# A change to a kernel

A Trainium2 kernel in raw Bass. Each change is traced through the code before it is run; then its result is given, and at the end why.

## The inputs

From the reference program:

~~~python
D_MODEL = 1024
BATCH = 1
SEQ = 256
DEPTH = 1
HEAD_DIM = 64
GRID_W = 64
NA_HEADS = 8
NA_KH_MAX = 8
NA_KW = 16
NA_QCB = NA_KW
NA_SPAN = 2 * NA_KW
SW_HEADS = 8
SW_KV_HEADS = 2
SW_WINDOW = 128
SW_BLOCK = 128
T5_BUCKETS = 32
T5_MAX_DIST = 128
FFN_HIDDEN = -(-8 * D_MODEL // (3 * 256)) * 256
A_W = NA_HEADS * HEAD_DIM
B_QW = SW_HEADS * HEAD_DIM
B_KVW = SW_KV_HEADS * HEAD_DIM
IN_WIDTHS = [A_W, A_W, A_W, B_QW, B_KVW, B_KVW, D_MODEL, D_MODEL]
IN_WIDTH = sum(IN_WIDTHS)
IN_SPLITS = list(np.cumsum(IN_WIDTHS)[:-1])
RMS_EPS = 1e-6
NEG_INF = -1e30
CHUNK = 64
MIX_WIDTH = D_MODEL
RET_WIDTH = MIX_WIDTH // 2
RWKV_WIDTH = MIX_WIDTH - RET_WIDTH
RET_HEADS = 4
RET_HEAD_DIM = RET_WIDTH // RET_HEADS
RWKV_HEAD_DIM = 64
RWKV_HEADS = RWKV_WIDTH // RWKV_HEAD_DIM
DECAY_LORA = 64
AAA_LORA = 64
GATE_LORA = 128
RWKV_COLS = 3 * RWKV_WIDTH + DECAY_LORA + AAA_LORA + GATE_LORA
IN_COLS = 4 * RET_WIDTH + RWKV_COLS
N_GROUPS = 4
EXPERTS_PER_GROUP = 8
TOP_K = 2
def setup_inputs(seed=0):
    out = dict(first_inputs(seed))
    for name, value in second_inputs(seed + 1).items():
        if name != "x":
            out[name + "_2"] = value
    return out
def setup_inputs(seed=0):
    import zlib
    import numpy as np
    out = dict(_drawn_inputs(seed))
    spreads = {}
    factors = {'q_norm_a': 3.502,
     'k_norm_a': 3.23,
     'q_norm_b': 4.144,
     'k_norm_b': 4.974,
     'sink_b': 6.514,
     't5_table': 3.097,
     'ret_gn_gain_2': 3.738,
     'rwkv_k_k_2': 3.939,
     'rwkv_gn_gain_2': 7.001,
     'norm2_gain_2': 2.877,
     'b_route_group_2': 8.0,
     'b_route_expert_2': 3.577,
     'final_norm_gain_2': 2.852}
    for name, (base, spread) in spreads.items():
        noise = np.random.default_rng([zlib.crc32(name.encode()), seed]).standard_normal(out[name].shape)
        drawn = base * np.exp(spread * noise) if base else spread * noise
        out[name] = __import__('jax').numpy.asarray(drawn.astype(out[name].dtype))
    for name, factor in factors.items():
        out[name] = (out[name] * factor).astype(out[name].dtype)
    return out
~~~

## The kernel

This version passes the check below. Parts that the changes do not touch are left out, as marked.

~~~python
from contextlib import ExitStack
import numpy as np
import concourse.bass as bass
from concourse import mybir
F32 = mybir.dt.float32
F32R = mybir.dt.float32r
I32 = mybir.dt.int32
ALU = mybir.AluOpType
ACT = mybir.ActivationFunctionType
AX = mybir.AxisListType.X
P = 128
T = 256
NT = T // P
D = 1024
# ... lines 15 to 17 left out
EPS = 1e-6
# ... lines 19 to 27 left out
RET_H, RET_D = 4, 128
# ... lines 29 to 33 left out
E = 32
EG = 4
CAP = 32
NG = E // EG
# ... lines 38 to 42 left out
QUAD = 2 * SLOT
NQ = 4
B0 = NSLOT * SLOT
def layout(*fields, base=0):
    at, out = base, {}
# ... lines 48 to 57 left out
LE = layout(("G", 256), ("Gw", 256), ("sg", 512), ("h", 512), ("GT", 256), ("gap", 256))
# ... lines 59 to 78 left out
ROWS = layout(("sink", 8), ("brt", 36), ("ret_gn", 512), ("rw_gn", 512))
def constants():
# ... lines 81 to 106 left out
    half = RET_D // 2
# ... lines 108 to 120 left out
def t5_one_hot():
    rel = np.arange(-(T - 1), T + 1)
    half, exact = 16, 8
# ... lines 124 to 275 left out
def build(nc, A, out):
# ... lines 277 to 284 left out
    MB = [b for b in range(8) if b not in last]
    MB += last
    with ExitStack() as ctx:
        def sb(name, shape, dt=F32):
            return ctx.enter_context(nc.sbuf_tensor(name, shape, dt))
        def sem(name):
            return ctx.enter_context(nc.semaphore(name))
# ... lines 292 to 301 left out
        xn = sb("xn", [P, NT, D])
# ... lines 303 to 311 left out
        st = sb("st", [P, 256])
        rt = sb("rt", [P, 1024])
        cnt = sb("cnt", [P, 2], I32)
        gain3 = sb("gain3", [P, DK])
        psum = ctx.enter_context(nc.psum_tensor("psum", [P, 8, 512], F32))
# ... lines 317 to 348 left out
        eps_col = st[:, 176:179]
# ... lines 350 to 383 left out
        S = [xn[:, c // 2, 512 + 256 * (c % 2):768 + 256 * (c % 2)].rearrange("p (i v) -> p i v", v=64) for c in range(NCH)]
        centred = piece(LM["gap"][0], P)
        PC = sb("PC", [P, 4, NCH])
        quad = [piece(QUAD * n, EG, 4 * 512) for n in range(NQ)]
        quad = [[q[:, j] for j in range(EG)] for q in quad]
# ... lines 389 to 395 left out
        GT = area(LE, "GT", NT, P, of=spent)
        sg, hh = (spent[:, LE[n][0]:LE[n][1]] for n in ("sg", "h"))
        hhT = area(LE, "sg", 4, P, of=spent)
        final_gain = rows[:, ROWS["ret_gn"][0]:ROWS["ret_gn"][0] + D]
        dd = featL[:, 4:8, :].rearrange("p a b -> p (a b)").rearrange("p (n c) -> p n c", n=2)
        SPLIT = {2: (featL[:, 4:8, :].rearrange("p a b -> p (a b)"), spent[:, LE["sg"][0]:LE["h"][1]]),
                 3: (final_gain, late[:], spent[:, LE["GT"][0]:LE["gap"][1]])}
        def held(at, j, lo):
            if at < NQ + 2:
                return quad[at][j][:, lo:lo + 512]
# ... lines 406 to 419 left out
        e2, gp, w1, w2 = (rt[:, 598 + 2 * n:600 + 2 * n] for n in range(4))
# ... lines 421 to 431 left out
        down0_filled = sem("down0_filled")
# ... lines 433 to 443 left out
        dve_step = sem("dve_step")
        act_step = sem("act_step")
        rms_ready = sem("rms_ready")
# ... lines 447 to 476 left out
        count_ready = sem("count_ready")
        quad_in = [[sem(f"quad_in{n}_{k}") for k in range(4)] for n in range(NQ + 1)]
        quad_in.append([sem("x_place_in")])
        quad_in.append({j: sem(f"split_place_in{j}") for j in SPLIT})
        pieces_read = sem("pieces_read")
        onehot_ready = sem("onehot_ready")
        shares_ready = sem("shares_ready")
        at_copied = sem("at_copied")
        u_first = sem("u_first")
        y_first = sem("y_first")
        centre_ready = sem("centre_ready")
        merge_ready = sem("merge_ready")
        oh1_ready = sem("oh1_ready")
        gathered = sem("gathered")
        xg_ready = sem("xg_ready")
        silu_ready = sem("silu_ready")
# ... lines 493 to 499 stand in the diff
        d1_ready = sem("d1_ready")
        scattered = sem("scattered")
        shifted = sem("shifted")
        factor_ready = sem("factor_ready")
        out_ready = sem("out_ready")
        out_done = sem("out_done")
        rpb = A["rpb"]
        RPB = rpb.shape[1]
        rpb_copies = nc.dram_tensor("rpb_copies", (8, GRID_W, RPB), F32, kind="Internal").ap()
# ... lines 509 to 512 left out
        def unit(name, *parts):
            uname[name] = len(units)
            units.append(parts)
# ... lines 516 to 520 left out
        unit(("br", 0), (0, 4, D, kxn(A["w_branch_a"], 0, D)))
        unit(("br", 1), (0, 4, D, kxn(A["w_branch_b"], 0, D)))
# ... lines 523 to 527 left out
        for u in range(-(-FFK // 4)):
            kn = min(4, FFK - 4 * u)
            unit(("down", u), (0, kn, D, A["w_down"][512 * u:512 * u + kn * P, :].rearrange("(k p) n -> p k n", p=P)))
# ... lines 531 to 538 left out
        for n, parts in enumerate(units):
            loads_so_far[n % NSLOT] += 16 * len(parts)
            unit_level.append(loads_so_far[n % NSLOT])
# ... lines 542 to 556 left out
        last_fill[("down", 5)] = ("down", 1, 1)
# ... lines 558 to 563 left out
        def chunk(name, c, view, hi, last):
            chunk_of[name, c] = len(chunks)
            chunks.append((name, view, hi))
            chunk_last.append(last)
# ... lines 568 to 588 left out
        for n in range(FFK // 2):
            chunk(("down", n // 2), n % 2, lambda of, n=n: wview(("down", n // 2), 0, of)[:, 2 * (n % 2):2 * (n % 2) + 2, :],
                  ring[(FFK + n) % 4],
                  ("down", 1, 1) if n == FFK // 2 - 1 else None)
# ... lines 593 to 601 left out
        before, taken = [], {}
        for g, (_, _, hi) in enumerate(chunks):
            before.append(taken.get(hi))
# ... lines 605 to 633 left out
        def bank(*key):
            return psum[:, index[key] % 8, :]
# ... lines 636 to 638 left out
            def link(self, ins):
                ins.then_inc(self.sem, 1)
                self.n += 1
                self.eng.wait_ge(self.sem, self.n)
# ... lines 643 to 649 left out
        moe_w = {"gate": A["w_gate_2"], "up": A["w_up_2"], "down": A["w_down_2"]}
        QUADS_PER_GROUP = 6
        ALLQ = NG * QUADS_PER_GROUP
        PLACES = (2, 3, 1, 0)
        ONCE = (2, 1, 2, 2)
        FIRST = [(*PLACES, NQ, NQ + 1)] * 2 + [(PLACES[0], NQ + 2, *PLACES[1:], NQ)] * 2
        def once(r, pair, q, j):
            return isinstance(r, int) and isinstance(pair, int) and pair * 12 + q < NQ + ONCE[j]
        def quad_place(r, pair, q, j):
            if not isinstance(r, int):
                return PLACES[q % NQ]
            if once(r, pair, q, j):
# ... lines 662 to 667 stand in the diff
            return [quad[at][j][:, 512 * n:512 * n + 512] for n in range(4)] if (at, j) in SPACED else [quad[at][j]]
        def quad_level(r, pair, q, j):
            more = 16 * (len(first_parts(quad_place(r, pair, q, j), j)) - 1)
            if not isinstance(r, int):
                less = 16 if q % NQ >= NQ - ONCE[j] else 0
                return r * (12 * 16) + pair * (3 * 16) + (q // NQ + 1) * 16 - less + more
            if once(r, pair, q, j):
                return 16 + more
            return pair * (3 * 16) + ((q - ONCE[j]) // NQ + 1) * 16 + more
# ... lines 677 to 681 left out
        def _(sp):
            for t in range(NT):
                nc.sync.dma_start(x[:, t, :], A["x"][t * P:(t + 1) * P, :]).then_inc(x_in[t], 16)
            for n, parts in enumerate(units):
                if n >= NSLOT:
                    old = names[n - NSLOT]
                    if old in last_fill:
                        wait_filled(sp, *last_fill[old])
                    else:
                        sp.wait_ge(down_read, 2 * old[1] + 2)
                if n == 0:
                    off, k, w, src = parts[0]
                    for h in range(2):
                        cols_ = slice(w // 2 * h, w // 2 * (h + 1))
                        nc.sync.dma_start(piece(off, k, w)[:, :, cols_], src[:, :, cols_]).then_inc((first_in, slot_in[0])[h], 16)
# ... lines 697 to 699 left out
            def load_quad(r, pair, q, read=None, pieces=range(4)):
                gp, q6 = q // QUADS_PER_GROUP, q % QUADS_PER_GROUP
                kind, half = ("gate", "up", "down")[q6 // 2], q6 % 2
                e0 = pair * (2 * EG) + gp * EG
                w = moe_w[kind][e0:e0 + EG] if isinstance(e0, int) else moe_w[kind][bass.ds(e0, EG)]
                w = w.rearrange("j (p k) n -> p j (k n)", p=P)
                for j in pieces:
                    assert not once(r, pair, q, j)
                    if once(r, pair, q - NQ, j):
                        sp.wait_ge(pieces_read, 4 * FIRST[j].index(quad_place(r, pair, q, j)) + (j + 1))
                    elif read is not None:
                        sp.wait_ge(pieces_read, read + (j + 1))
                    at = quad_place(r, pair, q, j)
                    nc.sync.dma_start(quad[at][j], w[:, j, 2048 * half:2048 * half + 2048]).then_inc(quad_in[at][j], 16)
            def first_load(at, j, *steps, lo=0, hi=4):
                q = FIRST[j].index(at)
                w = moe_w[("gate", "up", "down")[q // 2]][j].rearrange("(p k) n -> p (k n)", p=P)
                col = 2048 * (q % 2)
                for n, part in enumerate(first_parts(at, j)):
                    if lo <= n < hi:
                        if steps:
                            wait_filled(sp, *steps[n])
                        nc.sync.dma_start(part, w[:, col:col + part.shape[1]]).then_inc(quad_in[at][j], 16)
                    col += part.shape[1]
            def moe_stream(r, first):
                if first:
                    inv = lambda *names: [("inv", *name) for name in names]
                    wait_filled(sp, "ro", NT - 1)
                    first_load(2, 0, ("natl", "K", 1), ("natl", "V", 1), ("vraw", 1), *inv(("P2", 1)))
                    first_load(2, 1, *inv(("P2T", 1), ("X1", 1), ("P4", 1), ("P4T", 1)))
                    wait_emptied(sp, "mat", "Aak", 1)
                    first_load(NQ, 0, *inv(("T16T", 0), ("Z1", 0), ("Z1", 1), ("X4", 1)))
                    first_load(3, 3, ("mat", "Arb", 1), *inv(("Z2", 0), ("Z2", 1)), ("mT", 0, 0))
                    sp.wait_ge(mixed_ready, 1)
                    first_load(2, 2, ("Q", 0), ("Q", 1), ("gn", 0), ("gn", 1))
                    first_load(NQ, 1, *inv(("TT", 0), ("TT", 1)), ("WT", 0), ("WT", 1))
                    first_load(3, 2, ("mat", "Ark", 1), ("St", 1), ("U", 2, 1), ("mT", 1, 0))
                    sp.wait_ge(mixed_ready, NT)
                    wait_filled(sp, "U", NCH - 1, 1)
                    first_load(2, 3)
                    wait_filled(sp, "Y", 1, 1)
                    first_load(3, 0)
                    first_load(3, 1)
                    sp.wait_ge(mixed_ready, 2 * NT)
                    first_load(NQ, 2)
                    first_load(1, 2)
                    first_load(NQ + 2, 3, hi=2)
                    wait_filled(sp, "wo2", 0, 1)
# ... lines 748 to 750 left out
                    wait_filled(sp, "wo2", 1, 0)
                    first_load(1, 3)
                    first_load(0, 0)
                    wait_filled(sp, "wo2", 1, 1)
                    first_load(NQ + 2, 2)
                    first_load(NQ + 2, 3, lo=2)
                    first_load(0, 1)
                    first_load(0, 2)
                    wait_filled(sp, "logit", NT - 1)
                    first_load(NQ, 3)
                    sp.wait_ge(xn_ready, 2 * NT)
                    sp.wait_ge(scattered, 2 * NT)
                    first_load(NQ + 1, 0)
                    load_quad(0, 0, NQ + 1, pieces=(1,))
# ... lines 765 to 773 stand in the diff
                        load_quad(r, 0, q)
                    with sp.Fori(0, NG // 2 - 1) as pair:
                        for q in range(NQ, 12 + NQ):
                            load_quad(r, pair + q // 12, q % 12, r * (4 * ALLQ) + pair * 48 + 4 * (q - NQ))
                    for q in range(NQ, 12):
                        load_quad(r, NG // 2 - 1, q, r * (4 * ALLQ) + 4 * (ALLQ - 12 + q - NQ))
            moe_stream(0, True)
            sp.wait_ge(count_ready, 1)
            most = sp.value_load(cnt[0:1, 0:1], min_val=0, max_val=T)
            with sp.If(most > CAP):
                with sp.Fori(1, ROUNDS) as r:
                    with sp.If(most > r * CAP):
# ... lines 786 to 792 stand in the diff
        @block.gpsimd
        def _(pool):
            lo = COLS["norm3"][0]
            for a in range(8):
                nc.gpsimd.dma_start(gain3[16 * a:16 * a + 16, :],
                                    A["cols"][:, lo + a:lo + a + 1].rearrange("(b k) a -> b (k a)", k=DK),
                                    allow_slow_non_contiguous=True).then_inc(gain3_in, 16)
            pool.wait_ge(rpb_copied, 16)
            for h in range(8):
                for half in range(2):
                    src = bass.AP(tensor=rpb_copies.tensor, offset=h * GRID_W * RPB + (5 - half) * 31 + 15,
                                  ap=[[RPB - 1, GRID_W], [31, 6], [1, GRID_W]])
                    nc.gpsimd.dma_start(biasA[64 * half:64 * half + 64, h], src).then_inc(biasA_in, 16)
# ... lines 806 to 809 left out
            def link(ins):
                ins.then_inc(share_step, 1)
                steps[0] += 1
                pool.wait_ge(share_step, steps[0])
# ... lines 814 to 817 left out
            link(ptt(oh1, oh1, bc(w1, E), ALU.mult))
            link(ptt(oh2, oh2, bc(w2, E), ALU.mult))
            ptt(comb, oh1, oh2, ALU.add).then_inc(comb_ready, 1)
            pool.wait_ge(pieces_read, 8)
            nc.gpsimd.dma_start(final_gain, A["final_gain"].to_broadcast([P, D])).then_inc(gain_in, 16)
        @block.tensor
        def _(pe):
            begun = set()
            def begin(*key):
# ... lines 827 to 831 left out
                return psum[:, n % 8, :]
            def end(ins):
                ins.then_inc(filled, 1)
            mm, tr = nc.tensor.matmul, nc.tensor.transpose
            def mm_halves(o, lhs, rhs, start, stop):
                for r in (slice(0, 64), slice(64, 128)):
                    ins = mm(o[r], lhs[:, r], rhs, start=start, stop=stop, skip_group_check=True)
# ... lines 839 to 845 left out
            def norm_T():
                for t in range(NT):
                    for h in range(2):
                        transposes(("nt", 0, t, h), [xn[:, t, (4 * h + k) * P:(4 * h + k + 1) * P] for k in range(4)],
# ... lines 850 to 856 left out
            def spread(n):
                b = begin("rb", n)
                pe.wait_ge(diag_ready, n)
                end(mm(b[:, 0:T], con("ones"), diag.rearrange("p t q -> p (t q)"), start=True, stop=True))
            def mm3(o, lhs, rhs, start, stop):
                mm(o, lhs[0], rhs[0], start=start, stop=False, skip_group_check=True)
                mm(o, lhs[0], rhs[1], start=False, stop=False, skip_group_check=True)
                return mm(o, lhs[1], rhs[0], start=False, stop=stop, skip_group_check=True)
# ... lines 865 to 1033 left out
            for c in RW_ORDER:
# ... lines 1035 to 1040 left out
                if c == 0:
                    b = begin("ss")
                    pe.wait_ge(kk2_ready, 1)
                    for f in range(4):
                        ins = mm(b[32 * f:32 * f + 32, 0:T], con("same")[:, 0:P:4], kk2[:, f, :], start=True, stop=True,
                                 skip_group_check=True)
# ... lines 1047 to 1239 left out
            def u_state(banks, c):
# ... lines 1241 to 1243 left out
                for i in range(4):
                    for par in range(2):
                        r = head_rows(par)
                        ins = mm(banks[par][head_rows(c % 2), 64 * i:64 * i + 64], WT[r, i, CH * c:CH * c + CH], S[c][r, i, :],
                                 start=False, stop=True, skip_group_check=True)
# ... lines 1249 to 1325 left out
            ybank = {(t, n): psum[:, MB[2 * t + n], :] for t in range(NT) for n in range(2)}
            wait_emptied(pe, "logit", 1)
            def busy(n):
                for _ in range(n):
                    mm(psum[:, MB[4], 0:P], ident, ident, start=True, stop=True)
            for t in range(NT):
                for n in range(2):
                    ins = mm(ybank[t, n], ident, x[:, t, 512 * n:512 * n + 512], start=True, stop=False, skip_group_check=True)
                    ins.then_inc(scattered, 1)
            b = begin("rank")
            pe.wait_ge(route_ready, 1)
            mm_halves(b[:, 0:E], con("before"), selr[:, 0, :], True, True)
            mm_halves(b[:, E:2 * E], con("ones"), selr[:, 0, :], True, False)
            end(mm_halves(b[:, E:2 * E], con("before"), selr[:, 1, :], False, True))
            b = begin("count")
            for t in range(NT):
                ins = mm_halves(b[:, 0:E], con("ones"), selr[:, t, :], t == 0, t == NT - 1)
# ... lines 1343 to 1349 stand in the diff
                def expert_ready(q, j):
                    pe.wait_ge(quad_in[place(q, j)][j], quad_level(r, pair, q, j))
                def gather(step):
                    bank_, ks = GATHERS[step]
                    b = psum[:, MB[bank_], :].rearrange("p (k s) -> p k s", k=4)
                    for k in ks:
                        for t in range(NT):
                            ins = mm(b[:, k - ks[0], :], xn[:, t, k * P:(k + 1) * P],
                                     G[:, t].rearrange("p e s -> p (e s)"), start=t == 0, stop=t == NT - 1)
# ... lines 1359 to 1362 left out
                for m in range(2):
                    for half in range(2):
                        if m == 0 and half == 1:
                            if isinstance(n, int) and n == 0:
                                wait_emptied(pe, "count")
                            gather(2)
                        q = 6 * gp + 2 * m + half
                        for k in range(4):
                            if m == 0 and (half, k) in GATHERED_AT:
                                pe.wait_ge(xg_ready, 3 * n + GATHERED_AT.index((half, k)) + 1)
                            for j in range(EG):
                                if k == 0:
                                    expert_ready(q, j)
                                ins = mm(psum[32 * j:32 * j + 32, MB[4 + m], :], xg[:, 4 * half + k, 32 * j:32 * j + 32],
                                         held(place(q, j), j, 512 * k), start=half == 0 and k == 0,
                                         stop=half == 1 and k == 3, skip_group_check=True)
                                if k == 3:
                                    ins.then_inc(pieces_read, 1)
                pe.wait_ge(shares_ready, n + 1)
                b = psum[:, MB[6], 0:2 * P].rearrange("p (t q) -> p t q", t=NT)
# ... lines 1383 to 1386 left out
                b = psum[:, MB[7], :].rearrange("p (k s) -> p k s", k=4)
# ... lines 1388 to 1391 left out
                def down(q, j, k, half):
                    at_ = 1024 * (k % 2) + 512 * half
                    return mm(psum[32 * j:32 * j + 32, MB[4 + half], :], hhT[:, k, 32 * j:32 * j + 32],
                              held(place(q, j), j, at_), start=k == 0, stop=k == 3, skip_group_check=True)
                q = 6 * gp + 4
                for k in range(2):
                    for half in range(2):
                        for j in range(EG):
                            if k == 0 and half == 0:
                                expert_ready(q, j)
                            ins = down(q, j, k, half)
# ... lines 1403 to 1408 stand in the diff
                            if k == 2 and half == 0:
                                expert_ready(q, j)
                            ins = down(q, j, k, half)
                            if k == 3 and half == 1:
                                ins.then_inc(pieces_read, 1)
                    if half == 0:
                        ins.then_inc(down0_filled, 1)
                pe.wait_ge(gt_ready, n + 1)
                for half in range(2):
                    pe.wait_ge((d0_ready, d1_ready)[half], n + 1)
# ... lines 1419 to 1431 stand in the diff
            most = pe.value_load(cnt[0:1, 0:1], min_val=0, max_val=T)
            with pe.If(most > CAP):
                with pe.Fori(1, ROUNDS) as r:
                    with pe.If(most > r * CAP):
                        moe_round(r)
        @block.scalar
        def _(act):
            a = Steps(act, act_step)
            fn = nc.scalar.activation
            empty = lambda ins, *key: a.empty("act", ins, *key)
            def squares(n, ready):
                fn(warm[:], eps_col[:, 0:1], ACT.Sqrt)
                for t in range(NT):
                    ready(t)
                    s = st[:, 2 * n + t:2 * n + t + 1]
                    a.link(fn(xn[:, t, :], x[:, t, :], ACT.Square, accum_out=s))
                    fn(s, s, ACT.Sqrt, scale=1.0 / D, bias=eps_col[:, 0:1]).then_inc(rms_ready, 1)
            n_roots = [0]
            def root(lo, n, d, k):
                n_roots[0] += 1
                act.wait_ge(var_ready, n_roots[0])
                s = st[:, lo:lo + n]
                fn(s, s, ACT.Sqrt, scale=1.0 / d, bias=eps_col[:, k:k + 1]).then_inc(root_ready, 1)
            def high_part(g, *also):
# ... lines 1456 to 1465 left out
                fn(high, view, ACT.Copy).then_inc(hi_ready, 1)
            def high_resid(n, j):
                wait_emptied(act, "nt", n, j)
                low, high = (ffn_v, ffn_parts[0]) if n == 1 else (featL, featR)
                fn(high[:, 2 * j:2 * j + 2, :], low[:, 2 * j:2 * j + 2, :], ACT.Copy).then_inc(feat_hi, 1)
            def spread(n):
                wait_filled(act, "rb", n)
                empty(fn(inv_rows, bank("rb", n)[:, 0:T], ACT.Copy), "rb", n)
            def high_features():
                for t in range(NT):
                    for h in range(2):
                        wait_emptied(act, "nt", 0, t, h)
                        fn(featR[:, 4 * h:4 * h + 4, t * P:(t + 1) * P],
                           featL[:, 4 * h:4 * h + 4, t * P:(t + 1) * P], ACT.Copy).then_inc(feat_hi, 1)
# ... lines 1480 to 1498 left out
            def qk_moved(*names):
                for name in names:
                    nk = 2 if name == "kb" else 4
                    for t in range(NT):
                        wait_filled(act, "qkT", name, t)
                        empty(fn(dsts[name][:, :, t * P:(t + 1) * P],
                                 bank("qkT", name, t)[:, 0:nk * P].rearrange("p (k q) -> p k q", k=nk),
                                 ACT.Copy, scale=colp(name)), "qkT", name, t)
            act.wait_ge(ident_in, 32)
            for n in range(9):
# ... lines 1509 to 1516 left out
                empty(fn(nat[:, :, lo:lo + 256], bank("p1", u, c).rearrange("p (t n) -> p t n", t=NT), ACT.Copy), "p1", u, c)
                if n == 5:
                    wait_filled(act, "t5")
                    empty(fn(tb_sb, bank("t5")[:, 0:REL], ACT.Copy), "t5")
# ... lines 1521 to 1524 left out
            def high_moved(*key):
                h, t = key[1:] if key[0] == "oT" else (key[2], key[1])
                wait_filled(act, *key)
                fn(featR[:, 4 * h:4 * h + 4, t * P:(t + 1) * P],
                   bank(*key).rearrange("p (k q) -> p k q", k=4), ACT.Copy).then_inc(feat_hi, 1)
# ... lines 1530 to 1585 left out
            for u in range(FFK // 2):
# ... lines 1587 to 1591 left out
                fn(hT_parts[0][:, 2 * u:2 * u + 2, :], hTl[:, 2 * u:2 * u + 2, :], ACT.Copy).then_inc(hT_hi, 1)
# ... lines 1593 to 1597 left out
            squares(2, lambda t: wait_emptied(act, "down", t, 1))
            high_part(first["rw", 3] + 2)
            for n, c in enumerate(RW_ORDER):
# ... lines 1601 to 1607 left out
                if c == 3:
# ... lines 1609 to 1615 left out
                    fn(kk2, kk, ACT.Square).then_inc(kk2_ready, 1)
# ... lines 1617 to 1619 left out
                if c == 1:
# ... lines 1621 to 1623 left out
                    fn(Eex, Le, ACT.Exp, scale=-DECAY).then_inc(decay_ready, 1)
# ... lines 1625 to 1639 left out
            for name, dst in (("q", rqT), ("k", rkT)):
                for t in range(NT):
                    wait_filled(act, "rT", name, t)
                    empty(fn(dst[:, :, t * P:(t + 1) * P], bank("rT", name, t).rearrange("p (k q) -> p k q", k=4), ACT.Copy),
# ... lines 1644 to 1646 left out
            def token_rows(w):
                for t in range(NT):
                    wait_filled(act, "natl", w, t)
                    empty(fn(natl[w][:, t, :], bank("natl", w, t), ACT.Copy), "natl", w, t)
            token_rows("A")
            for t in range(NT):
                wait_filled(act, "ro", t)
                empty(fn(xn[:, t, 0:512], bank("ro", t), ACT.Copy), "ro", t)
            for par in range(2):
                wait_filled(act, "mat", "AT", par)
                fn(o32T[:, :, 4 * par:4 * par + 4, :], bank("mat", "AT", par).rearrange("p (t i q) -> p t i q", t=NT, i=4),
                   ACT.Copy).then_inc(at_copied, 1)
            token_rows("K")
            dst = {"P2": P2, "P2T": P2T, "P4": P4, "P4T": P4T, "P8T": P8T, "T16T": TT, "T32T": TT, "TT": TT, "Z1": Z, "Z2": Z}
            for name, who in INVERSE:
                if who == "act":
                    for t in range(NT):
                        wait_filled(act, "inv", name, t)
                        empty(fn(dst[name][:, t].rearrange("p i q -> p (i q)"), bank("inv", name, t), ACT.Copy), "inv", name, t)
# ... lines 1666 to 1669 left out
                if name == "Z2":
                    high_moved("mT", 0, 0)
                    root(48, RET_H, RET_D, 1)
                    for t in range(NT):
                        wait_filled(act, "Q", t)
                        empty(fn(Qn[:, t, :], bank("Q", t), ACT.Copy), "Q", t)
                    for t in range(NT):
                        wait_filled(act, "gn", t)
                        empty(fn(gnat[:, t, :], bank("gn", t), ACT.Copy), "gn", t)
            for c in range(2):
                wait_filled(act, "WT", c)
                empty(fn(WT.rearrange("p i (t c q) -> p c t i q", t=NT, c=2)[:, c],
                         bank("WT", c).rearrange("p (t i q) -> p t i q", t=NT, i=4), ACT.Copy), "WT", c)
            def y_moved(t):
                for par in range(2):
                    wait_filled(act, "Y", t, par)
                    yv = ynat[:, t, :].rearrange("p (i a v) -> p i a v", i=4, a=2)[:, :, par, :]
                    empty(fn(yv, bank("Y", t, par)[:, 0:256].rearrange("p (i v) -> p i v", i=4), ACT.Copy), "Y", t, par)
            for c in range(NCH):
# ... lines 1689 to 1691 left out
                r = slice(64 * (c % 2), 64 * (c % 2) + 64)
                wait_filled(act, "U", c, 1)
                empty(fn(Un[r, c // 2, 1, :], bank("U", c, 1)[r, 0:256], ACT.Copy), "U", c, 1)
# ... lines 1695 to 1701 left out
            fn(warm[:], eps_col[:, 0:1], ACT.Sqrt)
            wait_emptied(act, "wo2", 1, 0)
            for t in range(NT):
                part = st[:, 14 + t:15 + t]
                a.link(fn(xn[:, t, 0:768], x[:, t, 0:768], ACT.Square, accum_out=part))
                a.link(fn(part, part, ACT.Identity, scale=1.0 / D, bias=eps_col[:, 0:1]))
            wait_emptied(act, "wo2", 1, 1)
            for t in range(NT):
                s = st[:, 6 + t:7 + t]
                a.link(fn(xn[:, t, 768:], x[:, t, 768:], ACT.Square, accum_out=s))
                fn(s, s, ACT.Sqrt, scale=1.0 / D, bias=st[:, 14 + t:15 + t]).then_inc(rms_ready, 1)
            for t in range(NT):
                wait_emptied(act, "logit", t)
                fn(xn[:, t, :].rearrange("p (k q) -> p k q", k=DK), x[:, t, :].rearrange("p (q k) -> p k q", k=DK), ACT.Copy,
                   scale=st[:, 6 + t:7 + t]).then_inc(xn_ready, 1)
            act.wait_ge(group_ready, 1)
            for t in range(NT):
                fn(e4[:, t, :], e4[:, t, :], ACT.Exp, accum_out=gp[:, t:t + 1]).then_inc(exp_ready, 1)
            act.wait_ge(e2_ready, 1)
            fn(e2, e2, ACT.Exp).then_inc(exp_ready, 1)
            def moe_group(r, pair, gp):
                n = r * NG + pair * 2 + gp
                base = r * (4 * ALLQ) + pair * 48 + gp * 24
                act.wait_ge(pieces_read, base + 8)
                fn(sg, psum[:, MB[4], :], ACT.Silu).then_inc(silu_ready, 1)
                act.wait_ge(hT_filled, n + 1)
                fn(hhT.rearrange("p k s -> p (k s)"), psum[:, MB[7], :], ACT.Copy).then_inc(hT_ready, 1)
                act.wait_ge(down0_filled, n + 1)
                fn(dd[:, 0, :], psum[:, MB[4], :], ACT.Copy).then_inc(d0_ready, 1)
            def moe_round(r):
                with act.Fori(0, NG // 2) as pair:
# ... lines 1733 to 1740 stand in the diff
                        moe_round(r)
# ... lines 1742 to 1758 stand in the diff
            link = v.link
            empty = lambda ins, *key: v.empty("dve", ins, *key)
            tt, ts, stt = nc.vector.tensor_tensor, nc.vector.tensor_scalar, nc.vector.scalar_tensor_tensor
            red = nc.vector.tensor_reduce
            roots = [0]
            def root(ins, ap, meanwhile=None):
                ins.then_inc(var_ready, 1)
                roots[0] += 1
                if meanwhile:
# ... lines 1768 to 1770 left out
            def inverse(n, t):
                dve.wait_ge(rms_ready, NT * n + t + 1)
                s = st[:, 2 * n + t:2 * n + t + 1]
                link(nc.vector.reciprocal(s, s))
                return s
            def norm():
                for t in range(NT):
                    ts(xn[:, t, :], x[:, t, :], inverse(0, t), None, ALU.mult).then_inc(xn_ready, 1)
            def diagonals(n):
                for t in range(NT):
                    ins = ts(diag[:, t, :], ident, inverse(n, t), None, ALU.mult)
# ... lines 1782 to 1789 left out
            def resid_low(n, j):
# ... lines 1791 to 1793 left out
                cols_ = slice(2 * j, 2 * j + 2)
                tt(low[:, cols_, :], v_[:, cols_, :], high[:, cols_, :].bitcast(F32), ALU.subtract).then_inc(feat_lo, 1)
# ... lines 1796 to 1820 left out
            for k, e in enumerate((EPS, 1e-5, 64e-5)):
                nc.vector.memset(eps_col[:, k:k + 1], e).then_inc(eps_ready, 1)
# ... lines 1823 to 1829 left out
            def softmax_in(i):
                br, t, g = i // 4, i // 2 % 2, i % 2
                for par in range(2):
# ... lines 1833 to 1840 left out
                    empty(stt(pr, bank("S", i, par).rearrange("p (a k) -> p a k", a=2), HD ** -0.5, b, ALU.mult, ALU.add),
# ... lines 1842 to 1849 left out
                    ts(m, m, -1.0, None, ALU.mult).then_inc(max_ready, 1)
            tmp = area(L1, "probT", 4, 512)[:, 0:2, :]
            for units_, (s_lo, s_n), lows in zip((((0, 0, 8), (1, 512, 8)), ((3, 1536, 8), (4, 2048, 2))), QK_SUMS, ((6, 7), ())):
                at = s_lo
# ... lines 1854 to 1971 left out
            for n in range(2):
                for t in range(NT):
                    wait_filled(dve, "down", t, n)
# ... lines 1975 to 2071 left out
            stt(centred, con("same"), -1.0 / 64, ident, ALU.mult, ALU.add).then_inc(centre_ready, 1)
# ... lines 2073 to 2152 left out
            def rw_scale(t):
# ... lines 2154 to 2159 left out
                tt(xn[:, t, 512:1024], y, bonus_v[:, t, :], ALU.add).then_inc(mixed_ready, 1)
# ... lines 2161 to 2202 left out
            for t in range(NT):
# ... lines 2204 to 2206 left out
                empty(stt(o, bank("logit", t)[:, 0:36], s, row("brt"), ALU.mult, ALU.add), "logit", t)
# ... lines 2208 to 2220 left out
            link(stt(flat5(lg), flat5(one1), 3 * NEG, flat5(lg), ALU.mult, ALU.add))
# ... lines 2222 to 2231 left out
            empty(stt(rank, bank("rank")[:, 0:NT * E].rearrange("p (t e) -> p t e", t=NT), CHOSEN, selr, ALU.add, ALU.mult), "rank")
            def one_hot(es):
                slots = con("slot").unsqueeze(1).unsqueeze(1).to_broadcast([P, NT, EG, CAP])
                tt(G, slots, rank[:, :, es].unsqueeze(3).to_broadcast([P, NT, EG, CAP]), ALU.is_equal).then_inc(onehot_ready, 1)
            one_hot(slice(0, EG))
            wait_filled(dve, "count")
            empty(red(rt[:, 606:607], bank("count")[:, 0:E], AX, ALU.max), "count")
            nc.vector.tensor_copy(cnt[:, 0:1], rt[:, 606:607]).then_inc(count_ready, 1)
            dve.wait_ge(exp_ready, 16 + NT + 1)
            link(stt(w1, e2, 1.0, gp, ALU.add, ALU.mult))
            nc.vector.reciprocal(w1, w1).then_inc(share_ready, 1)
            def moe_group(r, pair, gp_):
                n = r * NG + pair * 2 + gp_
                base = r * (4 * ALLQ) + pair * 48 + gp_ * 24
                e0 = pair * (2 * EG) + gp_ * EG
                es = slice(e0, e0 + EG) if isinstance(e0, int) else bass.ds(e0, EG)
                def gathered_part(step):
                    bank_, ks = GATHERS[step]
                    lo, nk = ks[0], len(ks)
                    dve.wait_ge(gathered, 3 * n + step + 1)
                    tt(xg[:, lo:lo + nk, :], psum[:, MB[bank_], 0:P * nk].rearrange("p (k s) -> p k s", k=nk),
                       bc(gain3[:, lo:lo + nk], P), ALU.mult).then_inc(xg_ready, 1)
                if not isinstance(n, int) or n:
                    one_hot(es)
                gathered_part(0)
                gathered_part(1)
                dve.wait_ge(onehot_ready, n + 1)
                dve.wait_ge(comb_ready, 1)
                tt(Gw, G, comb[:, :, es].unsqueeze(3).to_broadcast([P, NT, EG, CAP]), ALU.mult).then_inc(shares_ready, 1)
                gathered_part(2)
                dve.wait_ge(pieces_read, base + 16)
                dve.wait_ge(silu_ready, n + 1)
                rows4 = lambda ap: ap.rearrange("s (q k) -> s q k", k=4)
                tt(hh.rearrange("s (k q) -> s q k", k=4), rows4(sg), rows4(psum[:, MB[5], :]), ALU.mult).then_inc(h_ready, 1)
                dve.wait_ge(gt_filled, n + 1)
                dve.wait_ge(scattered, 4 * (n + 1))
                nc.vector.tensor_copy(GT.rearrange("p t q -> p (t q)"), psum[:, MB[6], 0:2 * P]).then_inc(gt_ready, 1)
                dve.wait_ge(pieces_read, base + 24)
                nc.vector.tensor_copy(dd[:, 1, :], psum[:, MB[5], :]).then_inc(d1_ready, 1)
            def moe_round(r):
# ... lines 2272 to 2284 stand in the diff
                        ts(rank, rank, -float(CAP), None, ALU.add).then_inc(shifted, 1)
                        dve.wait_ge(shifted, r)
                        nc.vector.memset(rt[:, 607:608], 0.0)
                        moe_round(r)
# ... lines 2289 to 2302 stand in the diff
    g = {k: np.asarray(v) for k, v in inputs.items()}
    pk = lambda a: np.ascontiguousarray(a.reshape(-1, P).T)
    two = lambda a: np.concatenate([a[0], a[0]])[:, None]
    arrays = {
        "x": g["x"][0],
        "cst": constants(),
        "onehot": t5_one_hot(),
        "cols": np.concatenate([
            pk(g["norm_mix"][0]), pk(g["norm_ffn"][0]), pk(g["norm1_gain_2"][0]), pk(g["norm2_gain_2"][0]),
            two(g["q_norm_a"]), two(g["k_norm_a"]), two(g["q_norm_b"]), two(g["k_norm_b"]),
# ... lines 2313 to 2316 left out
        "final_gain": g["final_norm_gain_2"][None, :],
# ... lines 2318 to 2328 left out
    A = {k: nc.dram_tensor(f"in_{k}", a.shape, F32, kind="ExternalInput").ap() for k, a in arrays.items()}
    out = nc.dram_tensor("out", (T, D), F32, kind="ExternalOutput").ap()
    build(nc, A, out)
    r = _run(nc, [{f"in_{k}": a for k, a in arrays.items()}], core_ids=[0])
    return r.results[0]["out"].reshape(1, T, D)
~~~

## The check

Each version is built for the chip and then run in the instruction-level simulator with its race detector on. The run must end, and the outputs must be finite and agree with the reference within bounds. A version can fail by a data race, a semaphore race, a deadlock, NaN or inf, wrong values, a read of memory that it has not written, or a refusal by the build. The simulator fills memory that was never written with NaN and refuses most reads of bytes that still belong to an earlier tile.

## Change 1, to the kernel above

~~~diff
--- before.py
+++ after.py
@@ -493,7 +493,11 @@
         h_ready = sem("h_ready")
         gt_filled = sem("gt_filled")
         gt_ready = sem("gt_ready")
-        squared = sem("squared")
+        last_in = [sem(f"last_in{j}") for j in range(EG)]
+        tail_square = sem("tail_square")
+        tail_bias = sem("tail_bias")
+        tail_gained = sem("tail_gained")
+        out_ready_act = sem("out_ready_act")
         hT_filled = sem("hT_filled")
         hT_ready = sem("hT_ready")
         d0_ready = sem("d0_ready")
@@ -662,6 +666,7 @@
                 return FIRST[j][q]
             return PLACES[(q - ONCE[j]) % NQ]
         SPACED = ((2, 0), (2, 1), (2, 2), (NQ, 0), (NQ, 1), (3, 3), (3, 2))
+        LAST = (NG // 2 - 1, 2 * QUADS_PER_GROUP - 1)
         def first_parts(at, j):
             if at == NQ + 2:
                 return SPLIT[j]
@@ -765,9 +770,19 @@
                     load_quad(0, 0, NQ + 2, 8, pieces=(0, 2, 3, 1))
                     for q in range(NQ + 3, 12):
                         load_quad(0, 0, q, 4 * (q - NQ))
-                    with sp.Fori(1, NG // 2) as pair:
+                    with sp.Fori(1, NG // 2 - 1) as pair:
                         for q in range(12):
                             load_quad(0, pair, q, pair * 48 + 4 * (q - NQ))
+                    for q in range(11):
+                        load_quad(0, NG // 2 - 1, q, (NG // 2 - 1) * 48 + 4 * (q - NQ))
+                    w = moe_w["down"][E - EG:E].rearrange("j (p k) n -> p j (k n)", p=P)
+                    for k in (2, 3):
+                        for j in range(EG):
+                            if k == 2:
+                                sp.wait_ge(pieces_read, 4 * (ALLQ - 1 - NQ) + (j + 1))
+                            at = quad_place(0, *LAST, j)
+                            nc.sync.dma_start(quad[at][j][:, 1024 * (k - 2):1024 * (k - 1)],
+                                              w[:, j, 1024 * k:1024 * (k + 1)]).then_inc(quad_in[at][j] if k == 2 else last_in[j], 16)
                 else:
                     sp.wait_ge(pieces_read, r * (4 * ALLQ))
                     for q in range(NQ):
@@ -786,7 +801,7 @@
                         moe_stream(r, False)
             for t in range(NT):
                 for n in range(2):
-                    sp.wait_ge(out_ready, 2 * t + n + 1)
+                    sp.wait_ge(out_ready if t == n else out_ready_act, t + 1)
                     cols_ = slice(512 * n, 512 * n + 512)
                     nc.sync.dma_start(out[t * P:(t + 1) * P, cols_], xn[:, t, cols_]).then_inc(out_done, 16)
             sp.wait_ge(out_done, 16 * 2 * NT)
@@ -1343,7 +1358,7 @@
             end(ins)
             busy(3)
             wait_emptied(pe, "rank")
-            def moe_group(r, pair, gp):
+            def moe_group(r, pair, gp, final=False):
                 n = r * NG + pair * 2 + gp
                 base = r * (4 * ALLQ) + pair * 48 + gp * 24
                 place = lambda q, j: quad_place(r, pair, q, j)
@@ -1403,6 +1418,9 @@
                             if k == 1 and half == 1:
                                 ins.then_inc(pieces_read, 1)
                 q = 6 * gp + 5
+                if final:
+                    last_down(q, pair, down)
+                    return
                 for half in range(2):
                     for k in range(2, 4):
                         for j in range(EG):
@@ -1419,13 +1437,36 @@
                     for t in range(NT):
                         ins = mm(ybank[t, half], GT[:, t, :], dd[:, half, :], start=False, stop=False, skip_group_check=True)
                         ins.then_inc(scattered, 1)
+            def last_down(q, pair, down):
+                for half in range(2):
+                    for j in range(EG):
+                        if half == 0:
+                            pe.wait_ge(quad_in[quad_place(0, pair, q, j)][j], quad_level(0, pair, q, j))
+                        down(q, j, 2, half)
+                for j in range(EG):
+                    pe.wait_ge(last_in[j], 16)
+                    for half in range(2):
+                        ins = down(q, j, 3, half)
+                        if half == 0 and j == EG - 1:
+                            ins.then_inc(down0_filled, 1)
+                    ins.then_inc(pieces_read, 1)
+                pe.wait_ge(gt_ready, NG)
+                for t in range(NT):
+                    for half in range(2):
+                        if t == 0:
+                            pe.wait_ge((d0_ready, d1_ready)[half], NG)
+                        ins = mm(ybank[t, half], GT[:, t, :], dd[:, half, :], start=False, stop=False, skip_group_check=True)
+                        ins.then_inc(scattered, 1)
             def moe_round(r):
                 if isinstance(r, int):
                     for gp in range(2):
                         moe_group(r, 0, gp)
-                with pe.Fori(1 if isinstance(r, int) else 0, NG // 2) as pair:
+                with pe.Fori(1 if isinstance(r, int) else 0, NG // 2 - 1 if isinstance(r, int) else NG // 2) as pair:
                     for gp in range(2):
                         moe_group(r, pair, gp)
+                if isinstance(r, int):
+                    for gp in range(2):
+                        moe_group(r, NG // 2 - 1, gp, final=gp == 1)
             pe.wait_ge(xn_ready, 2 * NT)
             moe_round(0)
             pe.wait_ge(count_ready, 1)
@@ -1733,8 +1774,8 @@
                     for gp in range(2):
                         moe_group(r, pair, gp)
             act.wait_ge(count_ready, 1)
+            most = act.value_load(cnt[0:1, 0:1], min_val=0, max_val=T)
             moe_round(0)
-            most = act.value_load(cnt[0:1, 0:1], min_val=0, max_val=T)
             with act.If(most > CAP):
                 with act.Fori(1, ROUNDS) as r:
                     with act.If(most > r * CAP):
@@ -1742,17 +1783,20 @@
                         act.wait_ge(scattered, r * (4 * NG) + (4 + 4 * NG))
                         fn(st[:, 12:13], eps_col[:, 0:1], ACT.Copy)
             fn(warm[:], eps_col[:, 0:1], ACT.Sqrt)
-            for n in range(2):
-                for t in range(NT):
-                    act.wait_ge(scattered, 4 * NG + (2 * n + t + 1))
+            for t in range(NT):
+                for n in range(2):
+                    act.wait_ge(scattered, 4 * NG + (2 * t + n + 1))
                     s, half = st[:, 8 + t:9 + t], st[:, 10 + t:11 + t]
-                    a.link(fn(xn[:, t, 512 * n:512 * n + 512], psum[:, MB[2 * t + n], :], ACT.Square,
-                              accum_out=s if n else half))
-                    if n == 0:
-                        fn(half, half, ACT.Identity, scale=1.0 / D, bias=eps_col[:, 0:1]).then_inc(squared, 1)
-                    else:
-                        act.wait_ge(squared, t + 1)
-                        fn(s, s, ACT.Sqrt, scale=1.0 / D, bias=half).then_inc(rms_ready, 1)
+                    fn(x[:, t, 512 * n:512 * n + 512], psum[:, MB[2 * t + n], :], ACT.Square,
+                       accum_out=s if n else half).then_inc(tail_square, 1)
+                act.wait_ge(tail_square, 2 * t + 2)
+                act.wait_ge(tail_bias, t + 1)
+                fn(s, s, ACT.Sqrt, scale=1.0 / D, bias=half).then_inc(rms_ready, 1)
+            for t in range(NT):
+                y = xn[:, t, 512 - 512 * t:1024 - 512 * t]
+                act.wait_ge(tail_gained, t + 2)
+                act.wait_ge(factor_ready, t + 1)
+                fn(y, y, ACT.Copy, scale=st[:, 8 + t:9 + t]).then_inc(out_ready_act, 1)
         @block.vector
         def _(dve):
             v = Steps(dve, dve_step)
@@ -2272,13 +2316,15 @@
                 if isinstance(r, int):
                     for g in range(2):
                         moe_group(r, 0, g)
+                    held_count.append(dve.value_load(cnt[0:1, 0:1], min_val=0, max_val=T))
                 with dve.Fori(1 if isinstance(r, int) else 0, NG // 2) as pair:
                     for g in range(2):
                         moe_group(r, pair, g)
+            held_count = []
             dve.wait_ge(gain3_in, 16 * 8)
+            dve.wait_ge(count_ready, 1)
             moe_round(0)
-            dve.wait_ge(count_ready, 1)
-            most = dve.value_load(cnt[0:1, 0:1], min_val=0, max_val=T)
+            most = held_count[0]
             with dve.If(most > CAP):
                 with dve.Fori(1, ROUNDS) as r:
                     with dve.If(most > r * CAP):
@@ -2289,14 +2335,30 @@
                         dve.wait_ge(scattered, r * (4 * NG) + (4 + 4 * NG))
                         nc.vector.memset(rt[:, 608:609], 0.0)
             dve.wait_ge(gain_in, 16)
-            for t in range(NT):
+            def gained(t, n):
+                dve.wait_ge(tail_square, 2 * t + n + 1)
+                cols_ = slice(512 * n, 512 * n + 512)
+                tt(xn[:, t, cols_], psum[:, MB[2 * t + n], :], final_gain[:, cols_], ALU.mult).then_inc(tail_gained, 1)
+            def bias(t):
+                dve.wait_ge(tail_square, 2 * t + 1)
+                half = st[:, 10 + t:11 + t]
+                ts(half, half, 1.0 / D, EPS, ALU.mult, ALU.add).then_inc(tail_bias, 1)
+            def factor(t):
                 dve.wait_ge(rms_ready, NT * 4 + t + 1)
                 s = st[:, 8 + t:9 + t]
                 nc.vector.reciprocal(s, s).then_inc(factor_ready, 1)
                 dve.wait_ge(factor_ready, t + 1)
-                for n in range(2):
-                    cols_ = slice(512 * n, 512 * n + 512)
-                    stt(xn[:, t, cols_], psum[:, MB[2 * t + n], :], s, final_gain[:, cols_], ALU.mult, ALU.mult).then_inc(out_ready, 1)
+            bias(0)
+            gained(0, 0)
+            gained(0, 1)
+            factor(0)
+            bias(1)
+            gained(1, 0)
+            dve.wait_ge(tail_gained, 1)
+            ts(xn[:, 0, 0:512], xn[:, 0, 0:512], st[:, 8:9], None, ALU.mult).then_inc(out_ready, 1)
+            factor(1)
+            stt(xn[:, 1, 512:1024], psum[:, MB[3], :], st[:, 9:10], final_gain[:, 512:1024], ALU.mult,
+                ALU.mult).then_inc(out_ready, 1)
 def kernel(**inputs):
     import concourse.bacc as _bacc
     from concourse.bass_utils import run_bass_kernel_spmd as _run
~~~

### Trace

1. The diff, hunk by hunk.
   - Semaphores: `squared` goes. `last_in[0..3]`, `tail_square`, `tail_bias`, `tail_gained` and `out_ready_act` arrive.
   - `LAST` = (3, 11), since `NG` is 8 and `QUADS_PER_GROUP` is 6.
   - SP stream: the pair loop becomes pairs 1 and 2, pair 3 is unrolled for q 0..10, and q 11 is loaded in two column halves (`quad_in`, then `last_in`).
   - SP output: each quarter waits on `out_ready` or `out_ready_act`.
   - PE: `moe_group(..., final)`, a new `last_down` (banks MB[4], MB[5], then `ybank` MB[0..3]), and pair 3 unrolled.
   - ACT: `value_load` moves ahead of `moe_round(0)`. The tail squares into `x`, and ACT scales two output quarters.
   - DVE: `value_load` moves into `moe_round`. The tail is split into `bias`, `gained`, `factor` and two final products.

2. SP loads of pair 3. `load_quad(0, NG // 2 - 1, q, (NG // 2 - 1) * 48 + 4 * (q - NQ))` waits for 144+4(q-4)+j+1. For q=0, j=0 this is 129, which is 4·32+1: global quad 32, four back, piece 0. For q=10 it is 169, quad 42. Does an integer `pair` change the places? `once` tests 36+q < 6, false, and `once(r, pair, q - NQ, j)` tests 32+q < 6, also false. The place is therefore `PLACES[(q - ONCE[j]) % NQ]`, the same as with a symbolic pair. The expert slice is `e0:e0+EG` with e0 = 24 or 28. This closes.

3. The last quad. The wait is `4 * (ALLQ - 1 - NQ) + (j + 1)` = 172+j+1, the release of quad 43, the previous tenant of that slot. Source columns 1024k..1024(k+1) for k=2,3 go to destination columns 0..1024 and 1024..2048. `moe_w["down"][E - EG:E]` is experts 28..31, matching e0 = 24+4. The k=3 loads carry no wait of their own. Is that an early overwrite? SP has already passed the four k=2 waits, and those cover all four j. Closed.

4. Levels for that quad. `quad_level(0, 3, 11, j)` expects one more 16 on `quad_in[at][j]`, and only the k=2 DMA adds it. The k=3 DMA adds 16 to its own `last_in[j]`, awaited at 16. The Trainium skill warns that two DMAs in flight on one semaphore can satisfy a count between them. Here each j has a separate semaphore for each half, and the earlier load on `quad_in[at][j]` had been awaited by PE before the `pieces_read` that released the slot. Later rounds still count 16 per quad. Closed.

5. `last_down` data. `down(q, j, 2, half)` reads `at_` = 0 or 512, inside the first loaded half. `down(q, j, 3, half)` reads 1024 or 1536, inside the second. The `start` flag is only on k=0, issued in q=10, so both k=2 and k=3 accumulate, and all k of one output go to one bank and quadrant 32j. Nothing clears the bits between. Every (j, k, half) occurs once.

6. `last_down` signals. `down0_filled` is attached to j=3, half 0, k=3, the last write into MB[4]. The Trainium skill states that matmuls complete in program order, so ACT's copy of MB[4] meets only the remaining write into MB[5], another bank. `pieces_read` gains four, one per j on half 1, reaching 192 = 144+24+24, and DVE copies MB[5] at `base + 24` = 192. That is after the last j. The totals for a later round (`r * (4 * ALLQ)`) are intact.

7. Does the final scatter deadlock? PE waits `gt_ready` 8, `d0_ready` 8 and `d1_ready` 8. DVE's GT copy needs `scattered` 4·8 = 32, reached by the four initial products plus seven groups. DVE's d1 needs 192, already given. No cycle. With integer `n` = 6 and 7 the special branch `n == 0` is not taken, so `gather(2)` runs normally. `moe_round(0)` covers pair 0, then 1 and 2, then 3: eight groups.

8. Order of `scattered`. In `last_down` t is outer and half inner, so 33, 34, 35, 36 are (0,0), (0,1), (1,0), (1,1). ACT waits `4 * NG + (2 * t + n + 1)`, the same sequence. If extra rounds run, ACT and DVE first wait for the complete count of that round, so the old half-major order there does no harm.

9. PSUM banks in the tail. ACT squares MB[0] at 33 while PE may be writing MB[1..3]. DVE `gained(t, n)` waits `tail_square` 2t+n+1, when ACT has finished that bank. `gained(0, 1)` reads MB[1] while ACT is at most on MB[2] or MB[3], and `gained(1, 0)` reads MB[2] while ACT is on MB[3]. DVE's last `stt` on MB[3] follows `rms_ready` 10, which follows `tail_square` 4. No bank is shared at one time.

10. ACT now writes `x`. Who else touches it? The initial `ybank` products read it under `scattered` 1..4, and place `NQ + 1` loads weights into it for piece j=0, q=5 of pair 0. Outside `once` the places are only 0..3, so no later load reaches it. PE reads that piece in pair 0, long before increment 33, with PE completing in order. ACT's own copies out of `x` gave `xn_ready`, which PE awaited. Does `xn`, written by `gained`, still have readers? The last gathers precede 33 on PE, and `tail_square` carries that order to DVE. Closed.

11. The statistic. Slot `half` is the n=0 sum, s the n=1 sum. DVE makes half/D + EPS after `tail_square` 2t+1, and ACT's square root waits `tail_square` 2t+2 and `tail_bias` t+1. The result is sqrt(s/D + half/D + EPS), the same formula as before. The same-engine read of `accum_out` needs a semaphore, and it has one. `rms_ready` reaches 9 and 10, matching `NT * 4 + t + 1`.

12. Tail as a queue walk. DVE: bias(0) at 1, gained(0,0) at 1, gained(0,1) at 2, factor(0) at `rms_ready` 9. ACT reaches 9 after `tail_bias` 1, already issued. ACT then squares t=1, DVE does bias(1) and gained(1,0) at 3, and factor(1) at 10 needs `tail_bias` 2, issued before it. No cycle.

13. The output quarters. `tail_gained` 1, 2, 3 are (0,0), (0,1), (1,0). ACT t=0 takes `xn[:, 0, 512:1024]` at 2 and t=1 takes `xn[:, 1, 0:512]` at 3, each after `factor_ready` t+1. DVE scales (0,0) after `tail_gained` 1 and computes (1,1) whole. SP waits `out_ready` 1, `out_ready_act` 1, `out_ready_act` 2, `out_ready` 2 for (0,0), (0,1), (1,0), (1,1). All agree. `final_gain` is covered by `gain_in` 16 and is unchanged after it.

14. Moved register loads. ACT's load follows its `count_ready` wait. DVE waits `count_ready` 1 before `moe_round(0)` and loads after pair 0. `held_count` is defined before that call, and only the integer round appends. `cnt` has no further printed writer, and both values are loaded before the loop that they outlive.

15. Legality and space. Each new VectorE op reads one PSUM tensor at most, and ACT's PSUM to SBUF write is ordinary. No SBUF tensor is added. Seven net semaphores are added to a set partly left out, so that total cannot be formed.

16. The count, order and bank checks all close. The riskiest new access is ACT's square into `x`, closed by `act.wait_ge(scattered, 4 * NG + (2 * t + n + 1))`; the split last load is next, closed by `pe.wait_ge(last_in[j], 16)`. The remaining doubt lies in the omitted semaphore declarations and in the omitted lines of the group body. The forecast is a pass.

Verdict before the run: it passes the check (chance of passing: 90 in 100).

### Result

The version passed the check. It also gave the right result on a Trainium2 chip.

## Why change 1 passed

A near version failed with a data race:

~~~text
PsumBankConflict: PSUM bank conflict (core 0): Activation READ(psum) and the earlier DVE READ(psum) both use PSUM bank 0, partitions 0-31, and nothing orders them: the earlier instruction is DVE instruction #548 and engine Activation is only synchronized with DVE instructions through #546.
Prior Instruction I-10193 : DVE TensorTensor wait:S[scattered]>=33 out=[dt.float32@xn_set:[[2048, 128], [1, 512]]] in=[dt.float32@psum_set:[[4096, 128], [1, 512]], dt.float32@rows_set+44:[[1068, 128], [1, 512]]] op=AluOpType.mult  update:S[dve_step]++1
[cut]
~~~

From that version to this one (the hunks that bear on the fault; one other is left out):

~~~diff
--- before.py
+++ after.py
@@ -1791,14 +1788,14 @@
                     act.wait_ge(scattered, 4 * NG + (2 * t + n + 1))
                     s, half = st[:, 8 + t:9 + t], st[:, 10 + t:11 + t]
-                    ins = fn(x[:, t, 512 * n:512 * n + 512], psum[:, MB[2 * t + n], :], ACT.Square, accum_out=s if n else half)
-                    if n == 0:
-                        ins.then_inc(tail_square, 1)
-                    else:
-                        a.link(ins)
-                        act.wait_ge(tail_bias, t + 1)
-                        fn(s, s, ACT.Sqrt, scale=1.0 / D, bias=half).then_inc(rms_ready, 1)
-            act.wait_ge(tail_gained, 1)
-            act.wait_ge(factor_ready, NT)
-            fn(xn[:, 1, 512:1024], xn[:, 1, 512:1024], ACT.Copy, scale=st[:, 9:10]).then_inc(out_ready_act, 1)
+                    fn(x[:, t, 512 * n:512 * n + 512], psum[:, MB[2 * t + n], :], ACT.Square,
+                       accum_out=s if n else half).then_inc(tail_square, 1)
+                act.wait_ge(tail_square, 2 * t + 2)
+                act.wait_ge(tail_bias, t + 1)
+                fn(s, s, ACT.Sqrt, scale=1.0 / D, bias=half).then_inc(rms_ready, 1)
+            for t in range(NT):
+                y = xn[:, t, 512 - 512 * t:1024 - 512 * t]
+                act.wait_ge(tail_gained, t + 2)
+                act.wait_ge(factor_ready, t + 1)
+                fn(y, y, ACT.Copy, scale=st[:, 8 + t:9 + t]).then_inc(out_ready_act, 1)
         @block.vector
         def _(dve):
@@ -2340,9 +2337,9 @@
             dve.wait_ge(gain_in, 16)
             def gained(t, n):
-                dve.wait_ge(scattered, 4 * NG + (2 * t + n + 1))
+                dve.wait_ge(tail_square, 2 * t + n + 1)
                 cols_ = slice(512 * n, 512 * n + 512)
-                return tt(xn[:, t, cols_], psum[:, MB[2 * t + n], :], final_gain[:, cols_], ALU.mult)
+                tt(xn[:, t, cols_], psum[:, MB[2 * t + n], :], final_gain[:, cols_], ALU.mult).then_inc(tail_gained, 1)
             def bias(t):
-                dve.wait_ge(tail_square, t + 1)
+                dve.wait_ge(tail_square, 2 * t + 1)
                 half = st[:, 10 + t:11 + t]
                 ts(half, half, 1.0 / D, EPS, ALU.mult, ALU.add).then_inc(tail_bias, 1)
@@ -2352,18 +2349,15 @@
                 nc.vector.reciprocal(s, s).then_inc(factor_ready, 1)
                 dve.wait_ge(factor_ready, t + 1)
-            def scaled(t, n):
-                y = xn[:, t, 512 * n:512 * n + 512]
-                ts(y, y, st[:, 8 + t:9 + t], None, ALU.mult).then_inc(out_ready, 1)
-            link(gained(0, 0))
             bias(0)
-            link(gained(0, 1))
-            link(gained(1, 0))
+            gained(0, 0)
+            gained(0, 1)
             factor(0)
-            scaled(0, 0)
             bias(1)
-            gained(1, 1).then_inc(tail_gained, 1)
-            scaled(0, 1)
+            gained(1, 0)
+            dve.wait_ge(tail_gained, 1)
+            ts(xn[:, 0, 0:512], xn[:, 0, 0:512], st[:, 8:9], None, ALU.mult).then_inc(out_ready, 1)
             factor(1)
-            scaled(1, 0)
+            stt(xn[:, 1, 512:1024], psum[:, MB[3], :], st[:, 9:10], final_gain[:, 512:1024], ALU.mult,
+                ALU.mult).then_inc(out_ready, 1)
 def kernel(**inputs):
     import concourse.bacc as _bacc
~~~

The easiest place to break is that both ACT and DVE read each result bank in the tail: ACT squares `psum[:, MB[2 * t + n], :]`, and DVE multiplies the same bank by `final_gain`. In the near version both waited only for `scattered`, `4 * NG + (2 * t + n + 1)`, so PE's increment released them together. The message shows DVE's TensorTensor with `S[scattered]>=33`, which is `gained(0, 0)`, against an Activation read of PSUM bank 0, partitions 0-31, that nothing orders. The Activation instruction is likely the square of `MB[0]`; the cut text does not name it.

The passing version puts `tail_square` on every square and makes DVE wait `dve.wait_ge(tail_square, 2 * t + n + 1)`. Each bank therefore goes PE, then ACT, then DVE. The fourth bank has no `gained`: its `stt` on `psum[:, MB[3], :]` follows `factor(1)`, hence `rms_ready` 10, which ACT raises only after `tail_square` 4.

The deciding rule is the Trainium skill's PSUM page: two engines may not use one bank and quadrant together, two reads included. The message enforces the same rule. The version's own chip run also gave the right result.

The trace in hindsight. Step 9 decided it: it orders the two readers of MB[0], MB[1] and MB[2] through `tail_square`, and of MB[3] through `rms_ready` 10. Step 16 ranked the square into `x` as riskiest, while the near run shows the shared bank was the closer danger.

One false detail, in step 2: "`once` tests 36+q < 6". The bound is `NQ + ONCE[j]`, which is 5 for j=1 and 6 for the others; the test is still false.

The other counts hold, among them 129, 169, 172, 192, `scattered` 33 to 36 and seven net semaphores. Step 10 took place `NQ + 1` to be `x`, though the line that appends it to `quad` is left out. The result settles that the omitted semaphore declarations and group body broke nothing.

To carry over. When a change lets ACT and DVE both read one PSUM result bank, check that one engine waits on the other's completed read of that bank, because a shared wait on PE's increment leaves two reads that can collide.
